# Synchronisation of the expert-count reduction and the gate transpose that share a PSUM bank inside the MoE expert loop

A Trainium2 kernel in raw Bass, reviewed for correctness before it was run.

## The reference

~~~python
import math
import jax, jax.numpy as jnp
from jax import lax
import numpy as np
D_MODEL = 1024
BATCH = 1
SEQ = 256
DEPTH = 1
SSD_HEADS = 16
SSD_HEAD_DIM = 64
SSD_INNER = SSD_HEADS * SSD_HEAD_DIM
SSD_GROUPS = 2
SSD_STATE = 128
SSD_CONV = 4
SSD_CHUNK = 128
CONV_CH = SSD_INNER + 2 * SSD_GROUPS * SSD_STATE
SB_HEADS = 8
SB_HEAD_DIM = 64
SB_INNER = SB_HEADS * SB_HEAD_DIM
SB_BLOCK = 128
N_BRANCH = 2
MEM_LEN = 256
XA_HEADS = 4
XA_HEAD_DIM = 128
XA_INNER = XA_HEADS * XA_HEAD_DIM
N_EXPERTS = 32
TOP_K = 4
D_FF = D_MODEL
SWIGLU_LIMIT = 7.0
SWIGLU_ALPHA = 1.702
MOE_BLOCK = 256
EPS = 1e-6
SPLIT_Z = SSD_INNER
SPLIT_XBC = SPLIT_Z + CONV_CH
SPLIT_DT = SPLIT_XBC + SSD_HEADS
SPLIT_Q = SPLIT_DT + SB_INNER
SPLIT_K = SPLIT_Q + SB_INNER
SPLIT_V = SPLIT_K + SB_INNER
N_IN = SPLIT_V + N_BRANCH * D_MODEL
kernel_name = "hybrid_ssd_stickbreak_moe_block"
def rms_norm(x, g):
    xf = x.astype(jnp.float32)
    y = xf * lax.rsqrt(jnp.mean(xf * xf, axis=-1, keepdims=True) + EPS)
    return (y * g.astype(jnp.float32)).astype(x.dtype)
def causal_dwconv(u, w, b):
    c = u.shape[-1]
    y = lax.conv_general_dilated(u, w[:, None, :].astype(u.dtype), window_strides=(1,),
                                 padding=[(SSD_CONV - 1, 0)],
                                 dimension_numbers=('NWC', 'WIO', 'NWC'),
                                 feature_group_count=c)
    return y + b
def segsum(a):
    t = a.shape[-1]
    cs = jnp.cumsum(a, axis=-1)
    diff = cs[..., :, None] - cs[..., None, :]
    mask = jnp.tril(jnp.ones((t, t), dtype=bool))
    return jnp.where(mask, diff, -jnp.inf)
def ssd_chunked(xh, dt, a, bm, cm):
    bsz, s, h, p = xh.shape
    g, n = bm.shape[-2:]
    r = h // g
    c = s // SSD_CHUNK
    l = SSD_CHUNK
    dtype = xh.dtype
    xdt = (xh * dt[..., None].astype(dtype)).reshape(bsz, c, l, g, r, p)
    da = (dt * a).reshape(bsz, c, l, g, r).transpose(0, 3, 4, 1, 2)
    da_cs = jnp.cumsum(da, axis=-1)
    bc = bm.reshape(bsz, c, l, g, n)
    cc = cm.reshape(bsz, c, l, g, n)
    lmat = jnp.exp(segsum(da)).astype(dtype)
    cb = jnp.einsum('bclgn,bcsgn->bgcls', cc, bc)
    y_diag = jnp.einsum('bgrcls,bcsgrp->bclgrp', cb[:, :, None] * lmat, xdt)
    decay_states = jnp.exp(da_cs[..., -1:] - da_cs).astype(dtype)
    xw = xdt * decay_states.transpose(0, 3, 4, 1, 2)[..., None]
    states = jnp.einsum('bclgn,bclgrp->bcgrpn', bc, xw)
    chunk_tot = jnp.pad(da_cs[..., -1], ((0, 0), (0, 0), (0, 0), (1, 0)))
    decay_chunk = jnp.exp(segsum(chunk_tot)).astype(dtype)
    states0 = jnp.concatenate([jnp.zeros_like(states[:, :1]), states], axis=1)
    new_states = jnp.einsum('bgrzc,bcgrpn->bzgrpn', decay_chunk, states0)
    states_in = new_states[:, :-1]
    out_decay = jnp.exp(da_cs).astype(dtype).transpose(0, 3, 4, 1, 2)[..., None]
    y_off = jnp.einsum('bclgn,bcgrpn->bclgrp', cc, states_in) * out_decay
    return (y_diag + y_off).reshape(bsz, s, h, p)
def ssd_mixer(z, xbc_raw, dt_raw, conv_w, conv_b, dt_bias, a_log, d_skip, g_norm):
    bsz, s, _ = z.shape
    xbc = jax.nn.silu(causal_dwconv(xbc_raw, conv_w, conv_b))
    xs = xbc[..., :SSD_INNER]
    bm = xbc[..., SSD_INNER:SSD_INNER + SSD_GROUPS * SSD_STATE].reshape(bsz, s, SSD_GROUPS, SSD_STATE)
    cm = xbc[..., SSD_INNER + SSD_GROUPS * SSD_STATE:].reshape(bsz, s, SSD_GROUPS, SSD_STATE)
    xh = xs.reshape(bsz, s, SSD_HEADS, SSD_HEAD_DIM)
    dt = jax.nn.softplus(dt_raw.astype(jnp.float32) + dt_bias.astype(jnp.float32))
    a = -jnp.exp(a_log.astype(jnp.float32))
    y = ssd_chunked(xh, dt, a, bm, cm) + xh * d_skip[:, None]
    y = y.reshape(bsz, s, SSD_INNER) * jax.nn.silu(z)
    yg = rms_norm(y.reshape(bsz, s, SSD_GROUPS, SSD_INNER // SSD_GROUPS),
                  g_norm.reshape(SSD_GROUPS, SSD_INNER // SSD_GROUPS))
    return yg.reshape(bsz, s, SSD_INNER)
def stick_breaking_attention(q, k, v):
    bsz, s, h, dh = q.shape
    nb = s // SB_BLOCK
    scale = dh ** -0.5
    kt = k.transpose(0, 2, 1, 3)
    vt = v.transpose(0, 2, 1, 3)
    qb = q.reshape(bsz, nb, SB_BLOCK, h, dh).transpose(1, 0, 3, 2, 4)
    key_pos = jnp.arange(s)
    def block(args):
        q_blk, i = args
        q_pos = i * SB_BLOCK + jnp.arange(SB_BLOCK)
        logits = jnp.einsum('bhtd,bhsd->bhts', q_blk, kt).astype(jnp.float32) * scale
        mask = key_pos[None, :] < q_pos[:, None]
        log_beta = jax.nn.log_sigmoid(logits)
        log_stay = jnp.where(mask, jax.nn.log_sigmoid(-logits), 0.0)
        rev = lax.cumsum(log_stay, axis=3, reverse=True)
        after = jnp.concatenate([rev[..., 1:], jnp.zeros_like(rev[..., :1])], axis=-1)
        w = jnp.where(mask, jnp.exp(log_beta + after), 0.0)
        return jnp.einsum('bhts,bhsd->bthd', w.astype(vt.dtype), vt)
    out = lax.map(block, (qb, jnp.arange(nb)))
    return out.transpose(1, 0, 2, 3, 4).reshape(bsz, s, h * dh)
def memory_cross_attention(hn, memn, w_xq, w_xkv, w_xo):
    bsz, s, _ = hn.shape
    m = memn.shape[1]
    q = (hn @ w_xq).reshape(bsz, s, XA_HEADS, XA_HEAD_DIM)
    kv = memn @ w_xkv
    k = kv[..., :XA_INNER].reshape(bsz, m, XA_HEADS, XA_HEAD_DIM)
    v = kv[..., XA_INNER:].reshape(bsz, m, XA_HEADS, XA_HEAD_DIM)
    logits = jnp.einsum('bthd,bmhd->bhtm', q, k).astype(jnp.float32) * (XA_HEAD_DIM ** -0.5)
    p = jax.nn.softmax(logits, axis=-1).astype(v.dtype)
    o = jnp.einsum('bhtm,bmhd->bthd', p, v).reshape(bsz, s, XA_INNER)
    return o @ w_xo
def moe_ffn(hn, w_router, b_router, w_gu, b_gu, w_down, b_down):
    bsz, s, d = hn.shape
    t = bsz * s
    n_assign = t * TOP_K
    hf = hn.reshape(t, d)
    logits = (hf @ w_router + b_router).astype(jnp.float32)
    top_v, top_i = lax.top_k(logits, TOP_K)
    gate = jax.nn.softmax(top_v, axis=-1)
    e_flat = top_i.reshape(-1)
    tok_flat = jnp.arange(n_assign, dtype=jnp.int32) // TOP_K
    g_flat = gate.reshape(-1)
    order = jnp.argsort(e_flat)
    e_sorted = e_flat[order]
    tok_sorted = tok_flat[order]
    g_sorted = g_flat[order]
    counts = jnp.bincount(e_flat, length=N_EXPERTS)
    padded = (counts + MOE_BLOCK - 1) // MOE_BLOCK * MOE_BLOCK
    start = jnp.cumsum(counts) - counts
    pend = jnp.cumsum(padded)
    pstart = pend - padded
    rank = jnp.arange(n_assign, dtype=jnp.int32) - start[e_sorted]
    dest = pstart[e_sorted] + rank
    n_blocks = -(-n_assign // MOE_BLOCK) + N_EXPERTS
    n_rows = n_blocks * MOE_BLOCK
    row_tok = jnp.full((n_rows,), t, dtype=jnp.int32).at[dest].set(tok_sorted)
    row_gate = jnp.zeros((n_rows,), jnp.float32).at[dest].set(g_sorted)
    blk_start = jnp.arange(n_blocks) * MOE_BLOCK
    blk_expert = jnp.minimum(jnp.searchsorted(pend, blk_start, side='right'), N_EXPERTS - 1)
    xin = jnp.take(hf, row_tok, axis=0, mode='fill', fill_value=0).reshape(n_blocks, MOE_BLOCK, d)
    def expert_block(args):
        xb, e = args
        gu = xb @ w_gu[e] + b_gu[e]
        g_lin = jnp.minimum(gu[..., :D_FF], SWIGLU_LIMIT)
        u_lin = jnp.clip(gu[..., D_FF:], -SWIGLU_LIMIT, SWIGLU_LIMIT)
        act = g_lin * jax.nn.sigmoid(SWIGLU_ALPHA * g_lin) * (u_lin + 1.0)
        return act @ w_down[e] + b_down[e]
    yb = lax.map(expert_block, (xin, blk_expert)).reshape(n_rows, d)
    y = jnp.zeros((t, d), hn.dtype).at[row_tok].add(yb * row_gate[:, None].astype(yb.dtype), mode='drop')
    return y.reshape(bsz, s, d)
def setup_inputs(seed: int = 0) -> dict:
    key = jax.random.key(seed)
    ks = jax.random.split(key, 32)
    f32 = jnp.float32
    nrm = lambda k, shp, sc: jax.random.normal(k, shp, f32) * sc
    gain = lambda k, shp: 1.0 + 0.02 * jax.random.normal(k, shp, f32)
    u = jax.random.uniform(ks[5], (DEPTH, SSD_HEADS), f32)
    dt0 = jnp.exp(u * (math.log(0.1) - math.log(0.001)) + math.log(0.001))
    return {
        "x": nrm(ks[0], (BATCH, SEQ, D_MODEL), 1.0),
        "mem": nrm(ks[1], (BATCH, MEM_LEN, D_MODEL), 1.0),
        "g_mix": gain(ks[2], (DEPTH, D_MODEL)),
        "w_in": nrm(ks[3], (DEPTH, D_MODEL, N_IN), D_MODEL ** -0.5),
        "conv_w": nrm(ks[4], (DEPTH, SSD_CONV, CONV_CH), SSD_CONV ** -0.5),
        "conv_b": nrm(ks[6], (DEPTH, CONV_CH), 0.01),
        "dt_bias": dt0 + jnp.log(-jnp.expm1(-dt0)),
        "a_log": jnp.log(jax.random.uniform(ks[7], (DEPTH, SSD_HEADS), f32, 1.0, 16.0)),
        "d_skip": 1.0 + 0.1 * jax.random.normal(ks[8], (DEPTH, SSD_HEADS), f32),
        "g_ssd": gain(ks[9], (DEPTH, SSD_INNER)),
        "w_ssd_out": nrm(ks[10], (DEPTH, SSD_INNER, D_MODEL), SSD_INNER ** -0.5),
        "w_sb_out": nrm(ks[11], (DEPTH, SB_INNER, D_MODEL), SB_INNER ** -0.5),
        "w_out": nrm(ks[12], (DEPTH, D_MODEL, D_MODEL), D_MODEL ** -0.5),
        "g_xattn": gain(ks[13], (DEPTH, D_MODEL)),
        "g_mem": gain(ks[14], (DEPTH, D_MODEL)),
        "w_xq": nrm(ks[15], (DEPTH, D_MODEL, XA_INNER), D_MODEL ** -0.5),
        "w_xkv": nrm(ks[16], (DEPTH, D_MODEL, 2 * XA_INNER), D_MODEL ** -0.5),
        "w_xo": nrm(ks[17], (DEPTH, XA_INNER, D_MODEL), XA_INNER ** -0.5),
        "g_moe": gain(ks[18], (DEPTH, D_MODEL)),
        "w_router": nrm(ks[19], (DEPTH, D_MODEL, N_EXPERTS), D_MODEL ** -0.5),
        "b_router": nrm(ks[20], (DEPTH, N_EXPERTS), 0.01),
        "w_gu": nrm(ks[21], (DEPTH, N_EXPERTS, D_MODEL, 2 * D_FF), D_MODEL ** -0.5),
        "b_gu": nrm(ks[22], (DEPTH, N_EXPERTS, 2 * D_FF), 0.01),
        "w_down": nrm(ks[23], (DEPTH, N_EXPERTS, D_FF, D_MODEL), D_FF ** -0.5),
        "b_down": nrm(ks[24], (DEPTH, N_EXPERTS, D_MODEL), 0.01),
        "g_final": gain(ks[25], (D_MODEL,)),
    }
def reference(x, mem, g_mix, w_in, conv_w, conv_b, dt_bias, a_log, d_skip, g_ssd, w_ssd_out,
              w_sb_out, w_out, g_xattn, g_mem, w_xq, w_xkv, w_xo, g_moe, w_router, b_router,
              w_gu, b_gu, w_down, b_down, g_final):
    bsz, s, _ = x.shape
    h = x
    for i in range(DEPTH):
        n = rms_norm(h, g_mix[i])
        proj = n @ w_in[i]
        z = proj[..., :SPLIT_Z]
        xbc = proj[..., SPLIT_Z:SPLIT_XBC]
        dt_raw = proj[..., SPLIT_XBC:SPLIT_DT]
        q = proj[..., SPLIT_DT:SPLIT_Q].reshape(bsz, s, SB_HEADS, SB_HEAD_DIM)
        k = proj[..., SPLIT_Q:SPLIT_K].reshape(bsz, s, SB_HEADS, SB_HEAD_DIM)
        v = proj[..., SPLIT_K:SPLIT_V].reshape(bsz, s, SB_HEADS, SB_HEAD_DIM)
        gates = jax.nn.sigmoid(proj[..., SPLIT_V:])
        y_ssd = ssd_mixer(z, xbc, dt_raw, conv_w[i], conv_b[i], dt_bias[i], a_log[i],
                          d_skip[i], g_ssd[i]) @ w_ssd_out[i]
        y_sb = stick_breaking_attention(q, k, v) @ w_sb_out[i]
        merged = gates[..., :D_MODEL] * y_ssd + gates[..., D_MODEL:] * y_sb
        h = h + merged @ w_out[i]
        h = h + memory_cross_attention(rms_norm(h, g_xattn[i]), rms_norm(mem, g_mem[i]),
                                       w_xq[i], w_xkv[i], w_xo[i])
        h = h + moe_ffn(rms_norm(h, g_moe[i]), w_router[i], b_router[i], w_gu[i], b_gu[i],
                        w_down[i], b_down[i])
    return rms_norm(h, g_final)
_drawn_inputs = setup_inputs
def setup_inputs(seed=0):
    import zlib
    import numpy as np
    out = dict(_drawn_inputs(seed))
    spreads = {}
    factors = {'g_xattn': 6.092,
     'g_mem': 4.963,
     'b_gu': 44.394,
     'b_down': 51.048,
     'g_final': 7.864,
     'g_moe': 5.246,
     'b_router': 6.565}
    for name, (base, spread) in spreads.items():
        noise = np.random.default_rng([zlib.crc32(name.encode()), seed]).standard_normal(out[name].shape)
        drawn = base * np.exp(spread * noise) if base else spread * noise
        out[name] = __import__('jax').numpy.asarray(drawn.astype(out[name].dtype))
    for name, factor in factors.items():
        out[name] = (out[name] * factor).astype(out[name].dtype)
    return out
~~~

## The kernel before

This version failed with a data race:

~~~text
PsumBankConflict: PSUM bank conflict (core 0): DVE READ(ps) and the earlier PE WRITE(ps) both use PSUM bank 6, partitions 0-31, and nothing orders them: the earlier instruction is PE instruction #2167 and engine DVE is only synchronized with PE instructions through #2164. Two engines may not access one 2048-byte PSUM bank within the same 32-partition quadrant at the same time, reads included and whether or not their bytes overlap (here partitions 0-31 on PE and 0-127 on DVE): the bank is one single-ported RAM per partition and the hardware does not arbitrate. On trn2 the NEFF runs to completion and NRT reports TRAINIUM_NC_ERROR_TYPE_PSUM_COLLISION (NRT_EXEC_COMPLETED_WITH_ERR, code 1004), a colliding read can return corrupted data and a colliding Activation or DVE write is mostly dropped; measured for every pairing of a PE write, an Activation read or write and a DVE read or write in one block, clean across quadrants and across banks. Order the two with a semaphore wait, or put them on different banks. (neuron-cc's scheduler fences such pairs, in a pass concourse does not run; Tile serializes the accesses to each PSUM bank.)
Prior Instruction I-4039 :  PE Matmult out=[dt.float32@ps_set+3200:[[4096, 32], [1, 128]]] in=[dt.float32@ident_set:[[128, 128], [1, 128]], dt.float32@gate_d_set+32:[[64, 128], [1, 32]]] start_tensor_calc=True stop_tensor_calc=True tile_size=(128, 32) tile_position=(0, 0) 
[cut]
~~~

Parts that the change does not touch are left out, as marked.

~~~python
from contextlib import ExitStack
import numpy as np
import concourse.bass as bass
from concourse import mybir
F32 = mybir.dt.float32
F32R = mybir.dt.float32r
BF16 = mybir.dt.bfloat16
U32 = mybir.dt.uint32
I32 = mybir.dt.int32
ALU = mybir.AluOpType
ACT = mybir.ActivationFunctionType
AX = mybir.AxisListType
P = 128
D = 1024
T = 256
TB = T // P
KD = D // P
EPS = 1e-6
H_SSD, PD, NST, GRP = 16, 64, 128, 2
CONV = 4
NCB = (D + 2 * GRP * NST) // P
H_SB, DH = 8, 64
SB_IN = H_SB * DH
H_XA, DX = 4, 128
NE, TOPK, FF = 32, 4, 1024
LIM, ALPHA = 7.0, 1.702
COL_Z, COL_XBC = 0, D
COL_DT = COL_XBC + NCB * P
COL_Q = COL_DT + H_SSD
COL_K = COL_Q + SB_IN
COL_V = COL_K + SB_IN
COL_G = COL_V + SB_IN
RING = 12
CH = 2048
SW = 512
SLOTS = 64
GE = 4
BODY = 8
NIT = NE // BODY
NPASS = T // SLOTS
GROUPS = NPASS * NE // GE
TABW = (GROUPS + 1) * GE
PAIRS = 10
OLD_PAIRS = 8
GU_PR = KD // 2
EXP_PR = GU_PR + FF // P // 4
# ... lines 47 to 61 left out
STRIPES = stripes()
FIRST = {}
for _n, _s in enumerate(STRIPES):
    FIRST.setdefault(_s[0], _n)
CHUNKS = [(n, c) for n, st in enumerate(STRIPES) for c in range(st[3] // 4)]
CHUNKS.remove((FIRST["xv"], 1))
CHUNKS.insert(CHUNKS.index((FIRST["xq"], 1)) + 1, (FIRST["xv"], 1))
CHUNK_AT = {c: i for i, c in enumerate(CHUNKS)}
FRONT_CH = len(CHUNKS)
EMPTIED = sorted(range(len(STRIPES)), key=lambda n: CHUNK_AT[(n, STRIPES[n][3] // 4 - 1)])
# ... lines 72 to 78 left out
SPLIT = 3
KT = 4
RING_SPLIT = RING - 2 * SPLIT - 1
LO_DVE = 2
LAST_RAW = FRONT_CH - RING_SPLIT
X_SLOT, HALF_SLOT = RING_SPLIT, RING_SPLIT + 1
# ... lines 85 to 88 left out
LO_HALF = KT // 2
# ... lines 90 to 103 left out
KV_SMALL, GATES_XN = RING // 2, RING // 2 + 1
PAIR_ORDER = [1, X_SLOT // 2, KV_SMALL, halves_pair(FRONT_CH - 3), 0, GATES_XN,
              halves_pair(FRONT_CH - 2), halves_pair(FRONT_CH - 1)]
STEP_PR = BODY * EXP_PR
# ... lines 108 to 110 left out
DN_PR = EXP_PR - GU_PR
SPARE_PR, XCQ_PR = OLD_PAIRS, OLD_PAIRS + 1
MAIN_PR = NE * EXP_PR
# ... lines 114 to 117 left out
ONCE = PAIRS
GATHERED_IN = {3: (0, 2, 4, 6), **{n: (2 * (n % GE),) for n in range(GE, NE - GE)}}
GATHERS_BY = {n: GE + sum(len(GATHERED_IN.get(i, ())) for i in range(n + 1)) for n in range(NE)}
TURNED_IN = 6
BIASED_IN = (30, 31)
# ... lines 123 to 130 left out
NORMED = [1, 3, 5, 7]
WARM = (18, 8, 10)
XLO = {TR_MERGED: (2, 4)}
K_BANK = (5, 7, 4, 6)
SQUARED = {"x": 1, "y": 5, "mem": 7, "h1": 8, "h2": 10, "final0": 11, "final1": 12}
ROW_MIX, ROW_XATTN, ROW_MEM, ROW_SSD = 0, KD, 2 * KD, 3 * KD
ROW_CW = 4 * KD
ROW_CB = ROW_CW + CONV * NCB
ROWS = ROW_CB + NCB
def build(nc, x, mem, g_mix, w_in, conv_w, conv_b, dt_bias, a_log, d_skip, g_ssd, w_ssd_out,
# ... lines 141 to 145 left out
    with ctx:
        def sb(name, shape, dt=F32):
            return ctx.enter_context(nc.sbuf_tensor(name, shape, dt))
        def sem(name):
            return ctx.enter_context(nc.semaphore(name))
# ... lines 151 to 243 left out
        SBC = 3 * P
# ... lines 245 to 293 left out
        ps = ctx.enter_context(nc.psum_tensor("ps", [P, 8, 512], F32))
# ... lines 295 to 328 left out
        xq_half, xq_out, xa_trout_dve, xo_half, h2_added, h2_act, h2_dve, wr_ready = map(
            sem, ("xq_half", "xq_out", "xa_trout_dve", "xo_half", "h2_added", "h2_act", "h2_dve", "wr_ready"))
        rt_done, rt_max, rt_exp, rt_mask, rk_done, rk_ready, gt_out = map(
            sem, ("rt_done", "rt_max", "rt_exp", "rt_mask", "rk_done", "rk_ready", "gt_out"))
        hot_ready, gathered, gather_out = sem("hot_ready"), sem("gathered"), sem("gather_out")
        gl_ready, gu_read, sg_ready, act_ready = map(
# ... lines 335 to 531 left out
        N_CONST = 5 + 4 + 2 + 4 * 2
        @block.tensor
        def _(pe):
# ... lines 535 to 896 left out
            mm(ps[:, 7, NE:2 * NE], ones[:], mask[:, 0, :], start=True, stop=False)
            mm(ps[:, 7, NE:2 * NE], u_strict[:], mask[:, 1, :], start=False, stop=True).then_inc(rk_done, 1)
            pe.wait_ge(moe_in, 64)
            pe.wait_ge(sel_ready, 1)
# ... lines 901 to 921 left out
            def turn_gates():
                pe.wait_ge(rt_mask, 3)
                mm(ps[:, 6, T:T + NE], ones[:], mask[:, 0, :], start=True, stop=False)
                mm(ps[:, 6, T:T + NE], ones[:], mask[:, 1, :], start=False, stop=True).then_inc(rk_done, 1)
                for b in range(TB):
                    for half in range(2):
                        t = mm(ps[quadrant(half), 6, b * P:(b + 1) * P], gate_d[:, b, :], ident[:],
                               start=True, stop=True)
                t.then_inc(rk_done, 1)
            def combine(done=comb_done, each=False):
                for b in range(TB):
# ... lines 933 to 996 left out
            for n in range(NE):
# ... lines 998 to 1045 left out
                if n == TURNED_IN:
                    pe.wait_ge(gt_out, 1)
                    pe.wait_ge(rk_ready, 1)
                turn_hot(n)
# ... lines 1050 to 1092 left out
        def _(act):
# ... lines 1094 to 1329 left out
            for n in range(NE):
# ... lines 1331 to 1335 left out
                if n == TURNED_IN:
                    act.wait_ge(rk_done, 3)
                    af(gateT[:].rearrange("p b t -> p (b t)"), ps[0:2 * NE, 6, 0:T], ACT.Copy).then_inc(gt_out, 1)
                take_act(n)
                take_hot(n)
# ... lines 1341 to 1352 left out
        def _(dve):
            V = nc.vector
# ... lines 1355 to 1526 left out
            dve.wait_ge(silu_z, 1)
            V.tensor_tensor(xs[:], xs[:], z, ALU.mult).then_inc(y_full, 1)
            sb_clip(0)
            sb_clip(1)
            sb_mask(0)
            sb_mask(1)
            sb_take(0)
            sb_take(1)
            dve.wait_ge(rstd, 2)
            for b in range(TB):
                step(V.tensor_scalar(xs[:, b, 0:512], xs[:, b, 0:512], ss[:, 4 + 2 * b:5 + 2 * b], None, ALU.mult))
                V.tensor_scalar(xs[:, b, 512:], xs[:, b, 512:], ss[:, 5 + 2 * b:6 + 2 * b], None,
                                ALU.mult).then_inc(normed, 1)
            sb_softplus(2)
            sb_softplus(3)
            sb_clip(2)
            sb_clip(3)
            sb_mask(2)
            sb_mask(3)
            sb_take(2)
            sb_take(3)
            g_ssd_k = pcol[:, ROW_SSD:ROW_SSD + KD]
            low_tiles(xT_lo, xT_hi, g_ssd_k, (0, 1), y_hi, y_lo)
            dve.wait_ge(rstd, 3)
            normalise(memx, memx, 2, blocks=(0, 1))
            low_tiles(xT_lo, xT_hi, g_ssd_k, (2, 3), y_hi, y_lo)
            dve.wait_ge(gate_sig, 2)
            for n in range(2):
                c = slice(n * SW, (n + 1) * SW)
                s = FIRST["ssd_out"] + 2 * n
                dve.wait_ge(chunk_used, products_done(s))
                V.tensor_tensor(merged[:, :, c], ps[:, 2 * (s % 2):2 * (s % 2) + 2, :], gates[:, :, c],
                                ALU.mult).then_inc(stripe_out["dve"], 1)
                s += 1
                dve.wait_ge(chunk_used, products_done(s))
                V.tensor_tensor(scr2[:], ps[:, 2 * (s % 2):2 * (s % 2) + 2, :],
                                gates[:, :, D + n * SW:D + (n + 1) * SW], ALU.mult).then_inc(stripe_out["dve"], 1)
                dve.wait_ge(stripe_out["dve"], 2 * n + 2)
                i = V.tensor_tensor(merged[:, :, c], merged[:, :, c], scr2[:], ALU.add)
                i.then_inc(normed, 1)
                dve.wait_ge(normed, NORMED[TR_MEM] + n + 1)
                if n == 0:
                    low_tiles(mem_lo, mem_hi, pcol[:, ROW_MEM:ROW_MEM + KD], (0, 1, 2, 3), m_hi, m_lo)
            for half in range(2):
                for b in range(TB):
                    dve.wait_ge(xhi_ready, 2 * half + b + 1)
                    k, t = slice(4 * half, 4 * half + 4), slice(b * P, (b + 1) * P)
                    V.tensor_tensor(xT_lo[:, k, t], ps[:, 4 + 2 * b + half, :].rearrange("p (k t) -> p k t", k=4),
                                    xT_hi[:, k, t], ALU.subtract).then_inc(xlo_ready, 1)
            def add_stripe(name, n):
                s = FIRST[name] + n
                hc = h[:, :, n * SW:(n + 1) * SW]
                dve.wait_ge(chunk_used, products_done(s))
                V.tensor_tensor(hc, ps[:, 2 * (s % 2):2 * (s % 2) + 2, :], hc,
                                ALU.add).then_inc(stripe_out["dve"], 1)
            g_xattn_k = pcol[:, ROW_XATTN:ROW_XATTN + KD]
            add_stripe("out", 0)
            low_tiles(xT_lo, xT_hi, g_xattn_k, (0, 1), h_hi, h_lo)
            add_stripe("out", 1)
            dve.wait_ge(stripe_out["dve"], emptied(FIRST["out"] + 1)[1])
            squares(z, h, 8)
            low_tiles(xT_lo, xT_hi, g_xattn_k, (2, 3), h_hi, h_lo)
            dve.wait_ge(rstd, 4)
            for hd in range(H_XA):
                dve.wait_ge(xa_lg, hd + 1)
                u = slice(2 * hd, 2 * hd + 2)
                step(V.tensor_reduce(xas[:, 0, u], ps[:, 4 + hd, :].rearrange("p (b m) -> p b m", b=TB),
                                     AX.X, ALU.max, negate=True))
                V.tensor_tensor(xas[:, 0, u], xas[:, 0, u], ss[:, 8:8 + TB], ALU.mult).then_inc(xa_max, 1)
            for hd in range(H_XA):
                dve.wait_ge(xa_exp, 2 * hd + 2)
                u = slice(2 * hd, 2 * hd + 2)
                step(V.reciprocal(xas[:, 2, u], xas[:, 1, u]))
                V.tensor_tensor(prob[:, u, :], prob[:, u, :], xas[:, 2, u].unsqueeze(2).broadcast_to([P, TB, T]),
                                ALU.mult).then_inc(xa_prob, 1)
            for hd in range(2):
                dve.wait_ge(xa_tr, hd + 1)
                V.tensor_copy(probT[:, hd].rearrange("p m t -> p (m t)"), ps[:, 4 + hd, :]).then_inc(xa_trout_dve, 1)
            for i in range(2):
                dve.wait_ge(xa_oout, i + 1)
                V.tensor_tensor(o_lo[:, 2 * i:2 * i + 2, :].rearrange("p h t -> p (h t)"), ps[:, 4 + i, :],
                                o_hi[:, 2 * i:2 * i + 2, :].rearrange("p h t -> p (h t)"),
                                ALU.subtract).then_inc(xa_olo, 1)
            add_stripe("xo", 0)
            n = FIRST["xo"] + 1
            def add_block(b):
                hc = h[:, b, SW:2 * SW]
                V.tensor_tensor(hc, ps[:, 2 * (n % 2) + b, :], hc, ALU.add).then_inc(h2_added, 1)
            def h2_copy(half, bank):
                dve.wait_ge(tr_done, 4 * TR_H2 + 2 * half + 2)
                V.tensor_copy(nT[:, 4 * half:4 * half + 4, P:2 * P],
                              ps[:, bank, :].rearrange("p (k t) -> p k t", k=4)).then_inc(h2_dve, 1)
            def next_sel(col):
                V.tensor_copy(sel, identx[:, bass.ds(col, GE)].unsqueeze(2)
                              .broadcast_to([P, GE, SLOTS])).then_inc(sel_ready, 1)
            dve.wait_ge(xo_half, 1)
            add_block(0)
            h2_copy(0, 5)
            dve.wait_ge(chunk_used, products_done(n))
            add_block(1)
            dve.wait_ge(consts, N_CONST)
            next_sel(0)
            h2_copy(1, 4)
            dve.wait_ge(rstd, 5)
            dve.wait_ge(late_in, 48)
            for b in range(TB):
                dve.wait_ge(rt_done, b + 1)
                step(V.scalar_tensor_tensor(out=lg[:, b, :], in0=ps[:, 6 + b, 0:NE],
                                            scalar=ss[:, 10 + b:11 + b], in1=brt[:], op0=ALU.mult, op1=ALU.add))
                step(V.max(out=top8[:, b, :], in_=lg[:, b, :]))
                step(V.max_index(out=idx8[:, b, :], in_max=top8[:, b, :], in_values=lg[:, b, :]))
                step(V.tensor_copy(idxf[:, b], idx8[:, b, 0:TOPK]))
                step(V.tensor_tensor(oh4[:, b], iota_e[:].unsqueeze(1).broadcast_to([P, TOPK, NE]),
                                     idxf[:, b].unsqueeze(2).broadcast_to([P, TOPK, NE]), ALU.is_equal))
                V.tensor_reduce(mask[:, b], oh4[:, b].rearrange("p j e -> p e j"), AX.X, ALU.add).then_inc(rt_mask, 1)
            V.tensor_scalar(rsm[:, 0:TB], top8[:, :, 0], -1.0, None, ALU.mult).then_inc(rt_max, 1)
            dve.wait_ge(rt_mask, 2)
            dve.wait_ge(rk_done, 1)
            r0 = rankx[:, :, 0:NE]
            step(V.scalar_tensor_tensor(out=r0, in0=ps[:, 7, 0:TB * NE].rearrange("p (b e) -> p b e", b=TB),
                                        scalar=1.0, in1=mask[:], op0=ALU.add, op1=ALU.mult))
            iota_b = iota_s[:].unsqueeze(1).broadcast_to([P, GE, SLOTS])
            def next_onehot(col, ins_sem, dst=onehot_r):
                for b in range(TB):
                    i = V.tensor_tensor(dst[:, b], iota_b,
                                        rankx[:, b, bass.ds(col, GE)].unsqueeze(2).broadcast_to([P, GE, SLOTS]),
                                        ALU.is_equal)
                    if b == TB - 1:
                        i.then_inc(ins_sem, 1)
            def take_gathered(buf, k0, bank=7):
                g = gmoe[:, k0:k0 + 2].unsqueeze(2).broadcast_to([P, 2, T])
                V.tensor_tensor(buf[:, k0:k0 + 2, :], ps[:, bank, :].rearrange("p (k s) -> p k s", k=2), g,
                                ALU.mult).then_inc(gather_out, 1)
            next_onehot(0, hot_ready, onehot)
            def first_taken(k0):
                dve.wait_ge(gathered, k0 // 2 + 1)
                take_gathered(xgT[0], k0, 7 - k0 // 2 % 2)
            first_taken(0)
            first_taken(2)
            dve.wait_ge(rt_exp, 2)
            step(V.reciprocal(rsm[:, 4:4 + TB], rsm[:, 2:2 + TB]))
            step(V.tensor_tensor(g4[:], g4[:], rsm[:, 4:4 + TB].unsqueeze(2).broadcast_to([P, TB, TOPK]), ALU.mult))
            step(V.tensor_tensor(ohg, oh4, g4[:].unsqueeze(3).broadcast_to([P, TB, TOPK, NE]), ALU.mult))
            V.tensor_reduce(gate_d[:], ohg.rearrange("p b j e -> p b e j"), AX.X, ALU.add).then_inc(rt_mask, 1)
            dve.wait_ge(rt_mask, 3)
            step(V.memset(rankx[:, :, NPASS * NE:], -1.0))
            step(V.memset(gatex[:, :, NPASS * NE:], 0.0))
            for p_ in range(NPASS):
                c = slice(p_ * NE, (p_ + 1) * NE)
                if p_:
                    step(V.tensor_scalar(rankx[:, :, c], r0, -float(SLOTS * p_), None, ALU.add))
                step(V.tensor_copy(gatex[:, :, c], gate_d[:]))
            V.memset(yb, 0.0).then_inc(yb_ready, 1)
            first_taken(4)
            first_taken(6)
            def selections(gr, n, hot=onehot_r):
                dve.wait_ge(hot_ready, gr + 1)
                for b in range(TB):
                    i = V.tensor_tensor(gatehot[:, b],
                                        hot[:, b].unsqueeze(2).broadcast_to([P, GE, 2, SLOTS]),
                                        gatex[:, b, bass.ds(gr * GE, GE)].unsqueeze(2).unsqueeze(2)
                                        .broadcast_to([P, GE, 2, SLOTS]), ALU.mult)
                i.then_inc(gatehot_made, 1)
                dve.wait_ge(gathered, n + GE)
                dve.wait_ge(gatehot_made, gr + 1)
                next_onehot(gr * GE + GE, hot_ready)
            def activations(n, used):
                dve.wait_ge(chunk_used, used)
                V.tensor_scalar(gl, ps[:, 4, :], LIM, None, ALU.min).then_inc(gl_ready, 1)
                V.tensor_scalar(ul, ps[:, 5, :], LIM, -LIM, ALU.min, ALU.max).then_inc(gu_read, 1)
                dve.wait_ge(gl_ready, n + 1)
                dve.wait_ge(gu_read, n + 1)
                V.scalar_tensor_tensor(out=ul, in0=ul, scalar=1.0, in1=gl, op0=ALU.add,
                                       op1=ALU.mult).then_inc(up_ready, 1)
                dve.wait_ge(up_ready, n + 1)
                dve.wait_ge(sg_ready, n + 1)
                V.tensor_tensor(actv.rearrange("s (k q) -> s k q", k=4), ul.rearrange("s (q k) -> s k q", k=4),
                                sg.rearrange("s (q k) -> s k q", k=4), ALU.mult).then_inc(act_ready, 1)
            def take_down(used, combined):
                dve.wait_ge(chunk_used, used)
                if combined is not None:
                    dve.wait_ge(comb_done, combined)
                return V.tensor_copy(yb, ps[:, 6, :])
            for n in range(NE):
                if n % GE == 0:
                    if n > 0:
                        dve.wait_ge(ht_done, n)
                    selections(n // GE, n, onehot if n == 0 else onehot_r)
                activations(n, FRONT_CH + gu_at(n, GU_PR))
                for i, k0 in enumerate(GATHERED_IN.get(n, ())[:3]):
                    dve.wait_ge(gathered, GATHERS_BY[n - 1] + i + 1)
                    take_gathered(xgT[1 - n // GE % 2], k0)
                if n % GE == GE - 1:
                    next_sel(n + 1)
                if n > 0:
                    take_down(FRONT_CH + dn_at(n - 1, DN_PR), n - 1 if n > 1 else None).then_inc(yb_ready, 1)
                for k0 in GATHERED_IN.get(n, ())[3:]:
                    dve.wait_ge(gathered, GATHERS_BY[n])
                    take_gathered(xgT[1 - n // GE % 2], k0)
                if n == TURNED_IN:
                    dve.wait_ge(rk_done, 2)
                    V.tensor_reduce(cnt_f[:], ps[:, 6, T:T + NE], AX.X, ALU.max).then_inc(rk_ready, 1)
                    dve.wait_ge(rk_ready, 1)
                    V.tensor_copy(cnt_i[:], cnt_f[:]).then_inc(rk_ready, 1)
            def overflow_experts(it):
                for j in range(BODY):
                    n = it * BODY + (NE + j)
                    take_down(it * STEP_PR + (FRONT_CH + MAIN_PR + j * EXP_PR), n - 1).then_inc(yb_ready, 1)
                    if j % GE == 0:
                        selections(it * 2 + (NIT * 2 + j // GE), n)
                    activations(n, it * STEP_PR + (FRONT_CH + MAIN_PR + j * EXP_PR + GU_PR))
                    dve.wait_ge(gathered, n + GE + 1)
                    take_gathered(xgT[1 - j // GE], 2 * (j % GE))
                    if j % GE == GE - 1:
                        next_sel((it * 2 + (NIT * 2 + j // GE + 1)) * GE)
            with dve.If(overflow_cond(dve)):
                dve.wait_ge(gf_in, 16)
                for j in range(GE):
                    dve.wait_ge(gathered, NE + j + 1)
                    take_gathered(xgT[0], 2 * j)
                with dve.Fori(0, NPASS - 1) as p_:
                    with dve.Fori(0, NIT) as g:
                        overflow_experts(p_ * NIT + g)
                dve.wait_ge(chunk_used, FRONT_CH + NPASS * NE * EXP_PR)
                dve.wait_ge(comb_done, NPASS * NE - 1)
                dve.wait_ge(gf_in, 32)
            take_down(FRONT_CH + NE * EXP_PR, NE - 1).then_inc(yb_last, 1)
            whole = [ps[:, 2 * b:2 * b + 2, :].rearrange("p a d -> p (a d)") for b in range(TB)]
            dve.wait_ge(gf_in, 16)
            for b in range(TB):
                dve.wait_ge(rstd, 6 + b)
                V.scalar_tensor_tensor(out=xn[:, b, :], in0=whole[b], scalar=ss[:, 12 + b:13 + b], in1=gfin,
                                       op0=ALU.mult, op1=ALU.mult).then_inc(out_ready, 1)
_INS = ["x", "mem", "g_mix", "w_in", "conv_w", "conv_b", "dt_bias", "a_log", "d_skip", "g_ssd", "w_ssd_out",
        "w_sb_out", "w_out", "g_xattn", "g_mem", "w_xq", "w_xkv", "w_xo", "g_moe", "w_router", "b_router",
        "w_gu", "b_gu", "w_down", "b_down", "g_final"]
def kernel(**inputs):
    import concourse.bacc as bacc
    from concourse.bass_utils import run_bass_kernel_spmd
    nc = bacc.Bacc("TRN2", target_bir_lowering=False, num_devices=1, dynamic_dma_scratch_size=1024)
    arrays, args = {}, []
    for name in _INS:
        a = np.ascontiguousarray(inputs[name])
        arrays[f"in_{name}"] = a
        args.append(nc.dram_tensor(f"in_{name}", a.shape, mybir.dt.from_np(a.dtype), kind="ExternalInput").ap())
    args.append(nc.dram_tensor("out_h", (1, T, D), F32, kind="ExternalOutput").ap())
    build(nc, *args)
    r = run_bass_kernel_spmd(nc, [arrays], core_ids=[0])
    return r.results[0]["out_h"]
~~~

## The change

In expert iteration `TURNED_IN`, TensorE sums the routing mask into per-expert counts and transposes the gates, both in PSUM bank 6. ScalarE copies the transposed gates to `gateT`, and VectorE reduces the counts to one maximum that later decides whether the overflow passes run. The change makes VectorE begin its reduction once ScalarE's copy is complete. The three engines then use the bank one after another: TensorE writes, ScalarE reads, VectorE reads.

~~~diff
--- before.py
+++ after.py
@@ -1723,9 +1723,9 @@
                 for k0 in GATHERED_IN.get(n, ())[3:]:
                     dve.wait_ge(gathered, GATHERS_BY[n])
                     take_gathered(xgT[1 - n // GE % 2], k0)
                 if n == TURNED_IN:
-                    dve.wait_ge(rk_done, 2)
+                    dve.wait_ge(gt_out, 1)
                     V.tensor_reduce(cnt_f[:], ps[:, 6, T:T + NE], AX.X, ALU.max).then_inc(rk_ready, 1)
                     dve.wait_ge(rk_ready, 1)
                     V.tensor_copy(cnt_i[:], cnt_f[:]).then_inc(rk_ready, 1)
             def overflow_experts(it):
~~~

## The check

The check is the build for the chip, then a run in the instruction-level simulator with its race detector on. The run must end, and the outputs must be finite and agree with the reference within bounds. The ways it can end:

A. it passes
B. a data race: two accesses to the same memory (SBUF, PSUM or DRAM) that nothing orders, a PSUM bank conflict among them
C. a semaphore race: a wait that different increments can meet, or an increment or clear that is not ordered with a wait and can change what the wait sees
D. deadlock or hang: instructions wait on each other for ever, whether the build finds the cycle, the simulator stops, or the run times out
E. NaN or inf turns up in an output or on the way
F. wrong values: finite, but they differ from the reference by more than the check allows
G. a read of memory that was never written or still holds another tile's data, or an access out of bounds
H. the build refuses the kernel: no space, an operand or instruction that the hardware rules do not allow, or a check of the builder such as low-precision accumulation
I. the chip stops the program with an error

## The review, before the run

**Bank 6, TensorE writes against the VectorE read (the old failure).** `turn_gates` issues two count matmuls into columns 256–287, the second with `rk_done` → 2. Four transposes into columns 0–255 follow, the last with `rk_done` → 3.

The reported clock fits this. VectorE was synchronised through #2164, and #2167 writes `ps_set+3200`, which is 6·512 + 128, so b = 1, half = 0. The flagged read is therefore the `tensor_reduce` behind `rk_done` ≥ 2, overlapping the transposes.

The new wait is `dve.wait_ge(gt_out, 1)`. `gt_out` is raised on completion of the ScalarE copy, which sits behind `act.wait_ge(rk_done, 3)`. TensorE completes in order, so 3 covers all six matmuls, and the order reaches VectorE through ScalarE.

**Bank 6, ScalarE read against VectorE read.** The Trainium skill's PSUM page counts two reads by different engines in one bank and quadrant as a collision. The copy reads partitions 0–63 and the reduction reads 0–127. Waiting only for `rk_done` ≥ 3 would have left this pair open. Waiting for `gt_out` closes it.

**Bank 6, later TensorE writes.** Before `turn_hot(n)` TensorE has `pe.wait_ge(gt_out, 1)` and `pe.wait_ge(rk_ready, 1)`. `rk_ready` → 1 is attached to the reduction, so both readers are finished. The call site of `turn_gates` is not shown, so a bank-6 write between it and these waits cannot be excluded by reading. Such a write, if it touched partitions 0–63 and nothing ordered it after the copy, would also have conflicted with the ScalarE copy.

**Bank 6, earlier `take_down`.** VectorE reads the bank for expert 5 earlier in the same iteration. The old run reached the reduction without a complaint about `turn_gates` overwriting that read.

**Do the counts survive the transposes?** Each transpose has `start=True`. Per the same page this clears written-bits over bank × quadrant and leaves the data. The count group is closed by `stop=True` before the transposes, nothing accumulates onto it afterwards, and the columns are disjoint. Reading later returns the same counts.

**Deadlock.** The one new edge is from ScalarE's copy to VectorE's reduction, so a cycle needs the copy to depend on something VectorE does afterwards.
- The copy needs `rk_done` = 3. No wait stands in `turn_gates` between increments 2 and 3, and the old run had already executed #2167.
- ScalarE must reach its copy in iteration 6. VectorE has already passed `dve.wait_ge(sg_ready, n + 1)` in `activations(6)`, so ScalarE should be past its sigmoid for that expert. `take_act(6)` and `take_hot(6)` come after the copy.
- TensorE stops at `gt_out` and `rk_ready`. ScalarE raises the first without needing the second, then VectorE raises the second. The chain is linear.

**Semaphore counts.** Visible code increments `gt_out` once. `rk_done` goes 1, 2, 3; its visible remaining waits are 1 on VectorE and 3 on ScalarE. `rk_ready` is raised twice by VectorE, the second after `dve.wait_ge(rk_ready, 1)`, so no wait has two candidate increments. The block sits in the static `range(NE)` loop under `n == TURNED_IN`, so it runs once.

**SBUF hazards.** `cnt_f` is written by the reduction and read by `tensor_copy` behind `rk_ready` ≥ 1. `gate_d` and `mask` are guarded by `rt_mask` ≥ 3 on TensorE. The change moves none of these.

**Shapes, dtypes, numerics.** All unchanged. The counts are small integers, exact in fp32, and `cnt_i` receives the same value.

**Least trusted place.** The old run stopped at iteration 6, so everything after it is unproven: the use of `gateT` around `BIASED_IN`, the overflow condition, and the hidden lines of the TensorE and ScalarE loops. A second unordered pair there would be the likeliest failure.

Chances: A 0.79, B 0.08, C 0.02, D 0.04, E 0.01, F 0.04, G 0.01, H 0.005, I 0.005.

Forecast: A

## The result

The version passed the check. It also gave the right result on a Trainium2 chip.

## Why

**The pair that failed before.** The only change is the wait ahead of `V.tensor_reduce(cnt_f[:], ps[:, 6, T:T + NE], AX.X, ALU.max)`. With `dve.wait_ge(rk_done, 2)` the run stopped on a bank conflict in bank 6. With `dve.wait_ge(gt_out, 1)` it passed, so the two runs decide the cause.

The report's numbers fit. Offset 3200 is 6·512 + 128, which is the transpose with b = 1 and half = 0, the third of four. If instruction numbers run on without a gap, #2164 is three instructions earlier, which is the second count matmul. That matmul carries the increment to 2. The old wait therefore covered the data it read, columns 256–287, but not the four transposes that follow in the same bank. Disjoint columns do not help, because the tool message says "whether or not their bytes overlap".

**TensorE to VectorE now.** The last transpose raises `rk_done` to 3. ScalarE waits with `act.wait_ge(rk_done, 3)`, copies, and raises `gt_out` on the copy itself. VectorE waits for that. All six matmuls thus come before the reduction, although VectorE no longer waits on TensorE directly here.

**ScalarE to VectorE.** The copy reads `ps[0:2 * NE, 6, 0:T]`, partitions 0–63. The reduction reads partitions 0–127. Two reads by different engines in one bank and quadrant also conflict, by the same message. A wait of `rk_done` ≥ 3 would have removed the reported pair and left these two reads unordered (not run). Waiting on the copy closes both.

**The next TensorE writes.** In the `TURNED_IN` iteration TensorE has `pe.wait_ge(gt_out, 1)` and then `pe.wait_ge(rk_ready, 1)` before `turn_hot(n)`. The first `rk_ready` increment is on the reduction, so TensorE goes on only after both readers. Dropping the `rk_ready` wait could let a later down product write bank 6 during the reduction (not run).

**No cycle.** In code order ScalarE waits for `rk_done` = 3, copies and raises `gt_out`. VectorE waits for `gt_out`, reduces and raises `rk_ready`. TensorE has raised `rk_done` before it waits for either. If ScalarE's copy had stood behind a wait on `rk_ready`, ScalarE and VectorE would have waited for each other (not run).

**The counts outlive the transposes.** Each transpose uses `start=True`, which clears written-bits over the bank and quadrants it writes but leaves the data. Both count matmuls stand before the first transpose, so nothing is added to them afterwards. On the chip, had a transpose been issued between the two, the second, with `start=False`, would have found its bits cleared in the quadrants that transpose wrote and would have overwritten there, losing block 0's counts (not run).

**Semaphore values.** The block runs once, in a Python loop. The visible code raises `gt_out` once, so the wait for 1 has one source.

**Not settled.** The call site of `turn_gates` and `overflow_cond` are not printed. The report does not say why it named the third transpose rather than another. The runs do not show whether the overflow passes ran. A right output alone does not prove every count exact, since the printed code only turns their maximum into `cnt_i`.

## On a chip

A simulator pass leaves open the chip's real timing, and the chip does not arbitrate a PSUM bank: by the Trainium skill's PSUM page, two engines that do collide there raise an error status, and colliding reads mostly return wrong data, near the edge of the overlap even without the error. Here the result on a Trainium2 chip was also right, and the order in the visible code rests on semaphore waits and on TensorE completing its matmuls in program order, rather than on timing.

## The review in hindsight

The forecast was right. The deciding step was "Waiting only for `rk_done` ≥ 3 would have left this pair open. Waiting for `gt_out` closes it." It looked past the reported pair to the second reader of the bank and found that one wait orders both.

The deadlock check was also sound: it followed `rk_done`, `gt_out` and `rk_ready` in code order and found a line without a way back.

It named the stretch after iteration 6 as least trusted, since the earlier run had stopped there. The passing run covers that stretch for this input, and no second unordered pair was reported. The argument that the counts survive the transposes was correct on the written-bits rule.

One argument was looser than the others. For `take_down` it relied on the old run raising no complaint, where the line that orders `turn_gates` after that read is not printed. That was the best available, and it was presented as such.

## What to carry to other kernels

When several results share one PSUM bank, a reader must be ordered with every write that another engine makes to that bank and quadrant, earlier or later, not only after the matmul that made its own columns. After moving a wait to cure a reported pair, list every other engine that touches the bank, readers included, and check each pair. Waiting on the last other reader can order the writer as well, if that reader itself waits for the last write. Then follow the new edge in code order to see that the awaited engine needs nothing the waiter does later.
